# A change to a kernel

A Trainium2 kernel in raw Bass. Each change is traced through the code before it is run; then its result is given, and at the end why.

## The inputs

From the reference program:

~~~python
D_MODEL = 1024
BATCH = 1
SEQ = 256
DEPTH = 4
DEC_BATCH = 8
DEC_SEQ = 4
PAST_LEN = 2048
PAGE_SIZE = 128
N_MIXERS = 3
LAYER_MIXER = tuple(i % N_MIXERS for i in range(DEPTH))
N_GDN = LAYER_MIXER.count(0)
N_MLA = LAYER_MIXER.count(1)
N_MLSTM = LAYER_MIXER.count(2)
GDN_HEADS = D_MODEL // 128
GDN_DK = 128
GDN_DV = 128
GDN_CONV = 4
GDN_CHUNK = 64
GDN_QKV = GDN_HEADS * (2 * GDN_DK + GDN_DV)
GDN_Z = GDN_HEADS * GDN_DV
MLA_HEADS = D_MODEL // 128
MLA_NOPE = 128
MLA_ROPE = 64
MLA_V = 128
MLA_Q_RANK = 3 * D_MODEL // 8
MLA_KV_RANK = D_MODEL // 4
MLA_SCALE = (MLA_NOPE + MLA_ROPE) ** -0.5
ROPE_THETA = 10000.0
Q_BLOCK = 128
ML_HEADS = 4
ML_DK = D_MODEL // (2 * ML_HEADS)
ML_DV = D_MODEL // ML_HEADS
ML_CHUNK = 64
ML_QK = ML_HEADS * ML_DK
ML_V = ML_HEADS * ML_DV
D_FF = ((8 * D_MODEL // 3 + 127) // 128) * 128
EPS = 1e-6
kernel_name = 'hybrid_gdn_mla_mlstm_macaron_step'
~~~

The reference program's inputs, by name, type and shape:

~~~text
x_prompt: float32 [1, 256, 1024]
x_sample: float32 [8, 4, 1024]
state_gdn_S: float32 [2, 8, 8, 128, 128]
state_gdn_conv: float32 [2, 8, 3, 3072]
cache_mla_latent: float32 [1, 160, 128, 256]
cache_mla_rope: float32 [1, 160, 128, 64]
state_mlstm_C: float32 [1, 8, 4, 128, 256]
state_mlstm_n: float32 [1, 8, 4, 128]
state_mlstm_m: float32 [1, 8, 4]
page_table: int32 [8, 16]
norm_gains: float32 [4, 6, 1024]
w_ffn_up: float32 [4, 2, 1024, 5632]
w_ffn_down: float32 [4, 2, 2816, 1024]
gdn_w_in: float32 [2, 1024, 4112]
gdn_conv_w: float32 [2, 4, 3072]
gdn_a_log: float32 [2, 8]
gdn_dt_bias: float32 [2, 8]
gdn_norm_w: float32 [2, 128]
gdn_w_out: float32 [2, 1024, 1024]
mla_w_in: float32 [1, 1024, 704]
mla_q_norm: float32 [1, 384]
mla_kv_norm: float32 [1, 256]
mla_w_uq: float32 [1, 384, 1536]
mla_w_ukv: float32 [1, 256, 2048]
mla_w_out: float32 [1, 1024, 1024]
mlstm_w_in: float32 [1, 1024, 3080]
mlstm_i_bias: float32 [1, 4]
mlstm_f_bias: float32 [1, 4]
mlstm_w_out: float32 [1, 1024, 1024]
~~~

## The kernel

This version passes the check below. Parts that the changes do not touch are left out, as marked.

~~~python
from contextlib import ExitStack
import numpy as np
import concourse.bass as bass
from concourse import mybir
F32 = mybir.dt.float32
F32R = mybir.dt.float32r
I32 = mybir.dt.int32
ALU = mybir.AluOpType
ACT = mybir.ActivationFunctionType
AX = mybir.AxisListType
P = 128
D = 1024
KC = D // P
SEQ = 256
NB, NT = 8, 4
NS = NB * NT
T = SEQ + NS
# ... lines 18 to 23 left out
CH = 64
HG = 8
MH = 8
LH = 4
# ... lines 28 to 35 left out
UNIT = 2048
NRAW = 4
NSPL = 2
def tables():
    def pack(items):
        cols, at, n = [], {}, 0
# ... lines 42 to 47 left out
        return np.concatenate(cols, axis=1), at
# ... lines 49 to 67 left out
    seqcol = (np.arange(NS)[:, None] // NT == np.arange(NB)[None, :]).astype(np.float32)
    pickcol = np.zeros((P, 23), np.float32)
    pickcol[:, 15] = 1.0
    gdn += [("pickcol", pickcol), ("seq", np.tile(seqcol, (4, 1))), ("keep", rows(~start_g)), ("eye", np.eye(HG, dtype=np.float32)),
            ("pick", np.eye(HG, dtype=np.float32).reshape(HG, 2, 4).transpose(0, 2, 1).reshape(HG, 8))]
# ... lines 73 to 79 stand in the diff
    ang = (inv[:, None] * pos[None, :]).astype(np.float32)
    causal = np.where(i <= j, 0.0, NEG).astype(np.float32)
    own = np.full((NS, NB, NS), NEG, np.float32)
    for b in range(NB):
# ... lines 84 to 91 left out
SIGNALS = {
# ... lines 93 to 109 left out
        a_ev_a=40, a_ev_d=40, a_sp=8, a_spt=8, a_own_p=1, a_ce=1, a_wkt=4, a_cqn=3, a_ckv=1, a_cq_split=3, a_dve_seq=36,
        a_kr=1, a_q_cos=4, a_q=4, a_k=4, a_qz=1, a_qr2=1, a_olt=1, a_olf=2, a_s_hi=1,
        a_tok=1, a_pm=8, a_max=8, a_pn=8, a_o_low=8, a_o_split=1, a_own_m=1, a_own_s=1, a_smax=8,
        a_sol=8, a_cd=1, a_c=1, a_cb=2, a_po=1, a_so=1,
# ... lines 114 to 125 stand in the diff
DOWN_K = (6, 6, 5, 5)
NGAIN = DEPTH * 6 * KC
NCONV = 2 * 4 * (GQKV // P)
V_GAIN, V_CONV, V_GN = 0, NGAIN, NGAIN + NCONV
# ... lines 130 to 171 left out
def trunk(nc, a, subs):
# ... lines 173 to 187 left out
    def sem(name):
        name = place[here[0]][name][0] if name in place.get(here[0], {}) else name
        if name not in sems:
            sems[name] = ctx.enter_context(nc.semaphore(name))
        return sems[name]
    def before(name):
        return place[here[0]][name][1] if name in place.get(here[0], {}) else 0
    def once(eng, name, v):
        eng.wait_ge(sem(name), v + before(name))
    with ctx:
# ... lines 198 to 200 left out
        w_hi = [sb(f"w_hi{s}", [P, UNIT], F32R) for s in range(NSPL)]
        w_lo = [sb(f"w_lo{s}", [P, UNIT], F32R) for s in range(NSPL)]
        x = sb("x", [P, KC, T])
        xn_at = nc.sbuf_base
        xn_hi = sb("xn_hi", [P, KC, T], F32R)
        xn_lo = sb("xn_lo", [P, KC, T], F32R)
        base = sb("base", [P, 2 * P + CH])
        ident, swapped, ones = base[:, 0:P], base[:, CH:CH + P], base[:, P + CH:2 * P + CH]
        vec = sb("vec", [P, V_ALL])
        eps_t = sb("eps_t", [P, 4])
        rr = sb("rr", [P, 2, T])
# ... lines 212 to 217 stand in the diff
        mix_words = (nc.sbuf_usable_end - free_at) // 4
        def at(name, shape, word, dt=F32):
            assert word + int(np.prod(shape[1:])) <= mix_words, (name, mix_words)
            return nc.alloc_sbuf_tensor_at(name, shape, dt, offset=free_at + 4 * word)
# ... lines 222 to 227 left out
        hi_ready, lo_ready, unit_used = sem("hi_ready"), sem("lo_ready"), sem("unit_used")
# ... lines 229 to 238 left out
        def slot(u, i=0):
            return (u + sum(e + 2 <= u + (0 if isinstance(i, int) else 4) for e in entries)) % NSPL
# ... lines 241 to 248 left out
        def wview(buf, u):
            _, k, n = units[u]
            return buf[:, 0:k * n].rearrange("p (k n) -> p k n", k=k)
        def xin(t):
            return (y, sq, fbuf)[t][:].rearrange(("p k t -> p (k t)", "p a b t -> p (a b t)")[t == 2])[:, 0:D]
        def spread(buf, u):
            _, k, n = units[u]
# ... lines 256 to 262 left out
        def sp_unit(sp, u):
            if u >= NRAW:
                sp.wait_ge(lo_ready, u - NRAW + 1)
            if u == 0:
                sp.dma_start(wview(raw[0], 0)[:, 0:H], units[0][0][:, 0:H]).then_inc(sem("first_in"), 16)
                sp.dma_start(wview(raw[0], 0)[:, H:KC], units[0][0][:, H:KC]).then_inc(raw_in[0], 16)
                return
            sp.dma_start(wview(raw[u % NRAW], u), units[u][0]).then_inc(raw_in[u % NRAW], 16)
        def act_split(act, u, i=0):
# ... lines 272 to 275 left out
            if last_use > 0:
                act.wait_ge(unit_used, 4 * i + last_use)
# ... lines 278 to 292 left out
        def pe_unit(pe, u, outs, hi, lo, start, stop, i=0, ready=None, late=0, leave=None, first=0, middle=None):
            _, nk, n = units[u]
            pe.wait_ge(lo_ready, 4 * i + u + 1)
            wh, wl = wview(w_hi[slot(u, i)], u), wview(w_lo[slot(u, i)], u)
            for m, out in enumerate(outs):
                if late and m == 1:
                    pe.wait_ge(ln_done, late)
                elif middle is not None and m == 1:
                    middle()
                c = slice(m * P, min((m + 1) * P, n))
                for k in (*range(first, nk), *range(first)):
                    if ready is not None and m == 0:
                        ready(k)
                    st, sp_ = start and k == first, stop and k == (first - 1) % nk
                    pe.matmul(out, wh[:, k, c], hi(k), start=st, stop=False)
                    pe.matmul(out, wh[:, k, c], lo(k), start=False, stop=False)
                    last = pe.matmul(out, wl[:, k, c], hi(k), start=False, stop=sp_)
                if leave is not None and m == 0:
                    last.then_inc(half_used, 1)
                    pe_leave_part(pe, leave)
            last.then_inc(unit_used, 1)
# ... lines 314 to 358 left out
        def pe_filled(pe, u, bank, count, cols=T):
# ... lines 360 to 451 left out
        def pe_lead(pe, n):
# ... lines 453 to 457 left out
            def term(g, m, bank, hi, lo, stop):
                wh, wl = entry_weights(n, g)
# ... lines 460 to 532 left out
        def xn(part):
            return lambda k: part[:, k, :]
        def entry_weights(n, g):
            u = ubase[n] + g
            hi, lo = (second_hi, second_lo) if g else (w_hi[slot(u)], w_lo[slot(u)])
# ... lines 538 to 553 left out
        def pe_enter_unit(pe, n, outs, last_half_low=None):
            weights = [tuple(entry_weights(n, g)) for g in range(2)]
            for k in range(led(n), KC):
# ... lines 557 to 561 left out
                for g, out, c in outs:
                    hi, lo = weights[g]
# ... lines 564 to 600 left out
        def pe_out(pe, n, u0, hi, lo, ready, first=0):
# ... lines 602 to 611 left out
        def sp_ffn(sp, n):
            _, l, f = subs[n]
# ... lines 614 to 626 left out
        def pe_ffn(pe, n):
# ... lines 628 to 634 left out
            def pair(j, i, jj):
# ... lines 636 to 667 left out
        def act_ffn(act, n):
            u0, f0 = ubase[n], nffn[n] * PAIRS
            def pair(j, i, first=False, second=False):
# ... lines 671 to 700 left out
        def dve_ffn(dve, n):
            u0, f0 = ubase[n], nffn[n] * PAIRS
            def pair(j, i, first=False, second=False):
# ... lines 704 to 762 left out
        SP, PE, ACTE, DVE, POOL = {"ffn": sp_ffn}, {"ffn": pe_ffn}, {"ffn": act_ffn}, {"ffn": dve_ffn}, {}
        token_tiles = [(slice(0, P), a["x_prompt"][0, 0:P, :], a["y_prompt"][0, 0:P, :]),
                       (slice(P, 2 * P), a["x_prompt"][0, P:2 * P, :], a["y_prompt"][0, P:2 * P, :]),
                       (slice(SEQ, T), a["x_sample"].rearrange("b t d -> (b t) d"),
                        a["y_sample"].rearrange("b t d -> (b t) d"))]
        table = {k: v for k, (_, v) in TAB.items()}
        w = [0]
        def carve(name, shape):
            t = at(name, shape, w[0])
            w[0] += -(-int(np.prod(shape[1:])) // 8) * 8
            return t
        KDB = sq[0:NS, 4:8, :].rearrange("p k t -> p (k t)")[:, 0:NB * P].rearrange("p (b e) -> p b e", b=NB)
        if any(q[0] == "gdn" for q in subs):
# ... lines 776 to 788 left out
            CE, COLS = carve("g_ce", [P, 4, 18]), rr[:, 1, :]
# ... lines 790 to 845 left out
        smp = lambda v: v[..., SEQ:T]
        tile = lambda p: slice(p * P, (p + 1) * P)
        chunk = lambda p, e: slice(p * P + e * CH, p * P + e * CH + CH)
        LNB, GG, GB, SP_, AB = 0, 1, 2, 4, 6
# ... lines 850 to 852 left out
        DBANK, KQBANK, ZBANK, XBANK, XTBANK = ((2, 3), (4, 5)), (6, 7), (2, 6), (4, 5), (7, 3)
        TBANK, UBANK, WBANK = (1, 1, 1, 1, 1, 1, 4, 5), ((2, 4), (3, 7)), ((5, 6), (0, 2))
        SUBANK, QSBANK, AYBANK, OBANK = (4, 5), (2, 6), (3, 7), (2, 2, 4, 6, 3, 7)
        halves = lambda e: slice(e * CH, (e + 1) * CH)
        quarter = lambda q: slice(q * NS, (q + 1) * NS)
# ... lines 858 to 925 left out
                                   gt("seq")[:, :, None].to_broadcast([P, NB, P]), ALU.mult).then_inc(sem("g_ym"), 1)
# ... lines 927 to 1317 left out
        def act_gdn(act, n):
            gi, u0 = subs[n][2], ubase[n]
            by_token = lambda v: v.rearrange("p k (b t) -> p k b t", b=NB)
            def first_tap(i):
# ... lines 1322 to 1331 left out
                for k in range(2):
                    last = act.activation(cacc[:, slot_, k, 0:CW - 3], cbuf[:, slot_, k, 0:CW - 3], ACT.Copy,
                                          scale=vec[:, r + k:r + k + 1])
# ... lines 1335 to 1364 left out
            def first_high(g):
# ... lines 1366 to 1368 left out
                hi, _ = split_first(n, g)
# ... lines 1370 to 1379 left out
            def v_scaled(t):
                g, p = t // 4, t // 2 % 2
                once(act, "g_t", t + 1)
                for hh in range(4):
                    c = 8 * p + 4 * g + hh
                    last = act.activation(Vb[:, g, p, hh, :], psum[:, TBANK[t], hh * P:(hh + 1) * P], ACT.Copy,
                                          scale=CE[:, 0, c:c + 1])
# ... lines 1387 to 1446 left out
            seq, cnt = sem("g_act_seq"), [1]
# ... lines 1448 to 1471 left out
            def q_scaled(p):
                for g in range(2):
                    once(act, "g_qs", 2 * p + g + 1)
                    for hh in range(4):
                        c = 8 * p + 4 * g + hh
                        rows = slice(0, P) if p else halves(1 - g)
                        last = act.activation(O[rows, g, p, hh, :], psum[rows, QSBANK[g], hh * P:(hh + 1) * P], ACT.Copy,
                                              scale=CE[rows, 3, c:c + 1])
# ... lines 1480 to 1488 left out
            def normed(p, g):
                for hh in range(4):
                    c = 8 * p + 4 * g + hh
                    last = act.activation(O[:, g, p, hh, :], O[:, g, p, hh, :], ACT.Copy, scale=RO[:, c:c + 1])
                last.then_inc(sem("g_on"), 1)
# ... lines 1494 to 1533 left out
        def act_gates(act, part):
            seq = sem("g_act_seq")
# ... lines 1536 to 1559 left out
        def dve_gdn(dve, n):
            gi, u0 = subs[n][2], ubase[n]
            seq, cnt = sem("g_dve_seq"), [0]
# ... lines 1563 to 1601 left out
            dve.tensor_copy(smask_r[:], gt("smask")).then_inc(sem("g_tabr"), 1)
# ... lines 1603 to 1618 left out
            both = y[0:HG, SP_:SP_ + 2, :]
# ... lines 1620 to 1634 left out
                                      gt("eye")[:, None, :].to_broadcast([HG, 12, HG]), ALU.mult).then_inc(sem("g_egx"), 1)
# ... lines 1636 to 1695 left out
            def first_low(g):
                once(dve, "g_x", g + 1)
                hi, lo = split_first(n, g)
# ... lines 1699 to 1764 left out
            def gated(k):
                p, g = (None, None, 0, 0, 1, 1)[k], k % 2
                once(dve, "g_ot", max(k, 1) + 1)
                src = psum[:, OBANK[k], o_cols(k)]
# ... lines 1769 to 1841 left out
        def gates(dve, step):
            once(dve, "g_lnp", 1)
            once(dve, "g_alog", 1)
            both = y[0:HG, SP_:SP_ + 2, :]
# ... lines 1846 to 1853 left out
            dve.tensor_copy(gsm[:, 8:16, None], g4[:, :, NT - 1:NT]).then_inc(sem("g_gl"), 1)
            dve.tensor_tensor(rows8(GB), rows8(GG), rows8(LNB), ALU.add).then_inc(sem("g_rows"), 1)
        def gate_ends(dve):
# ... lines 1857 to 1861 left out
            dve.tensor_tensor(smp(ends).rearrange("h (b t) -> h b t", b=NB),
                              g4[:, :, NT - 1:NT].to_broadcast([HG, NB, NT]), g4, ALU.subtract).then_inc(sem("g_rows"), 1)
# ... lines 1864 to 1872 left out
        if any(q[0] == "mlstm" for q in subs):
            w[0] = 0
            LC = 256
# ... lines 1876 to 1889 stand in the diff
            nall, nout = carve("l_nall", [P, LH + NB * LH]), carve("l_nout", [LH + NB * LH, P])
            DN, RD, RS = carve("l_dn", [P, 2, LH]), carve("l_rd", [P, 2, LH]), carve("l_rs", [P, 3])
            gb, m0, mnew = carve("l_gb", [LH, 2]), carve("l_m0", [LH, NB]), carve("l_mnew", [LH, 1 + NB])
# ... lines 1893 to 1899 stand in the diff
            LFT = [lf[:, 512 * k:512 * k + 512].rearrange("p (h i) -> p h i", h=4) for k in range(4)]
            LFS = [lf[:, 2048 + P * g:2048 + P * g + P].rearrange("p (h i) -> p h i", h=4) for g in range(2)]
        def lt(name):
            o, n_, r = table["c_mlstm"][name]
            return ltab[0:r, o:o + n_]
        rows4 = lambda r: y[0:LH, r, :]
        LM, LWI, LNM, LWJ, LI, LB, LA, LMT = range(8)
# ... lines 1907 to 1917 stand in the diff
                sp_unit(sp, u)
            once(sp, "unit_used", u0)
            sp.dma_start(ltab[:], a["c_mlstm"]).then_inc(sem("l_tab_in"), 16)
# ... lines 1921 to 1932 left out
            for p in range(2):
                once(sp, "l_c_new", 16 * p + 16)
                for h in (2 * p, 2 * p + 1):
                    sp.dma_start(a["ml_C_s"][g, :, h].rearrange("b d e -> d b e"), Cin[h][:, :, 0:LC]
                                 ).then_inc(sem(("l_c0_saved", "l_c_out0")[h > 0]), 16)
# ... lines 1938 to 1940 left out
            for h in range(LH):
                sp.dma_start(a["ml_C_p"][g, 0, h], Cp[:, h, 0:LC]).then_inc(sem("l_c_out1"), 16)
# ... lines 1943 to 1954 left out
        def pool_mlstm(pool, n):
            once(pool, "l_qw", 1)
            pool.memset(QM[:], 0.0).then_inc(sem("l_zero"), 1)
            once(pool, "l_zero", 1)
# ... lines 1959 to 1972 stand in the diff
            once(pe, "l_tab_in", 80)
            pe.transpose(psum[:, 6, 0:NB * LH], nrow[:], ident[0:NB * LH, 0:NB * LH]).then_inc(sem("l_n_turned"), 1)
            for i in range(1, 8):
# ... lines 1976 to 1999 stand in the diff
            for h in (0, 1):
                ml_products(pe, h)
            o_tile(pe, n, 1, ())
# ... lines 2003 to 2027 left out
            pe.wait_ge(lo_ready, u0 + 14)
            wh, wl = wview(w_hi[slot(u0 + 13)], u0 + 13), wview(w_lo[slot(u0 + 13)], u0 + 13)
# ... lines 2030 to 2041 left out
            last.then_inc(unit_used, 1)
            once(pe, "l_nall", 1)
            pe.transpose(psum[0:LH + NB * LH, 7, 0:P], nall[:], ident).then_inc(sem("l_n_turned"), 1)
            pe_out(pe, n, u0 + 13, xn(xn_hi), xn(xn_lo), None, first=1)
# ... lines 2046 to 2071 stand in the diff
            wh, wl = wview(w_hi[slot(u)], u), wview(w_lo[slot(u)], u)
            out, c, pairs = psum[:, t % 2, 0:T], tile(t % 2), list(pairs)
            for k in range(KC):
                pe.matmul(out, wh[:, k, c], xn_hi[:, k, :], start=k == 0, stop=False)
                pe.matmul(out, wh[:, k, c], xn_lo[:, k, :], start=False, stop=False)
                last = pe.matmul(out, wl[:, k, c], xn_hi[:, k, :], start=False, stop=k == KC - 1)
                if k == KC - 1:
                    last.then_inc(unit_used if t % 2 else sem("l_zt"), 1)
                if k in ((1, 4, 7), (2, 6), (1, 5))[max(t - 5, 0)] and pairs:
                    ml_update(pe, pairs.pop(0))
        def ml_samples(pe):
            once(pe, "l_n0", 1)
            once(pe, "l_tabr", 1)
            bank = psum[:, 6, :]
            pe.matmul(bank[:, 0:NS], identL[:], smaskL[:], start=True, stop=False)
            for h in range(LH):
# ... lines 2088 to 2116 stand in the diff
                pe.matmul(psum[quarter(h), 7, 0:LC + 1], WSs[quarter(h), :], lvs[quarter(h), :], start=True, stop=False)
            once(pe, "l_qm", 1)
            for h in range(LH):
                once(pe, f"l_c_in{h}", 16)
            for b in range(NB):
                for h in range(LH):
                    last = pe.matmul(psum[quarter(h), 7, 0:LC + 1], QM[:, h, b, :], Cin[h][:, b, :], start=False,
                                     stop=b == NB - 1)
# ... lines 2125 to 2138 stand in the diff
                once(pe, "l_w", 4)
                once(pe, "l_st", 4)
                once(pe, "l_ones", 1)
            else:
# ... lines 2143 to 2149 left out
            last.then_inc(sem("l_num"), 1)
        def ml_keys_turned(pe, p):
# ... lines 2152 to 2154 left out
            last.then_inc(sem("l_kt"), 1)
        def ml_state(pe, h):
# ... lines 2157 to 2159 left out
            last.then_inc(sem("l_cp"), 1)
        def ml_turned(pe, k):
# ... lines 2162 to 2167 left out
            else:
                once(pe, "l_hs", 1)
                once(pe, "l_f", 1)
                for e in range(2):
                    last = pe.transpose(psum[:, 4, tile(e)], Hs[:, tile(e)], ident)
            last.then_inc(sem("l_ot"), 1)
# ... lines 2174 to 2191 stand in the diff
                    act.wait_ge(seq, before("l_act_seq") + 1)
                    act.activation(tmp4(2), tmp4(1), ACT.Ln, bias=ones[0:LH, 0:1]).then_inc(sem("l_lnp"), 1)
                elif i == 2:
                    act_split(act, u0 + 5)
# ... lines 2196 to 2202 stand in the diff
                else:
                    act.wait_ge(unit_used, u0 + 10 + t // 2)
                act.activation(lo[:, t, :], psum[:, t % 2, 0:T], ACT.Copy).then_inc(sem("l_o"), 1)
            def o_sigmoid(j):
# ... lines 2207 to 2211 left out
                act.activation(v, v, ACT.Sigmoid).then_inc(sem("l_sg"), 1)
            def weights(h):
                once(act, "l_d", h + 1)
                src = psum[:, 2 + h % 2, :]
                act.activation(WST[:, h, 0:SEQ], src[:, 0:SEQ], ACT.Exp, bias=LCOL[:, h:h + 1])
                act.activation(WST[:, h, SEQ:384], src[:, SEQ:384], ACT.Exp, bias=LCOL[:, LH + h:LH + h + 1]
                               ).then_inc(sem("l_w"), 1)
            def normed(it):
                once(act, "l_r", it + 1)
                for h in range(LH):
                    act.activation(Hn[:, it, h, :], psum[:, NBANK[it][h], 0:LC], ACT.Copy, scale=RD[:, it, h:h + 1]
# ... lines 2223 to 2230 stand in the diff
            weights(2)
            weights(3)
            act_split(act, u0 + 11)
            act.preload_act_table_set("sigmoid_and_others")
            o_sigmoid(0)
            once(act, "l_r_s", 1)
            act.activation(Hs[:], psum[:, 7, 0:LC], ACT.Copy, scale=RS[:, 2:3]).then_inc(sem("l_hs"), 1)
# ... lines 2238 to 2246 left out
            for h in range(LH):
                once(act, "l_cp", h + 1)
                act.activation(Cp[:, h, :], psum[:, CBANK[h], 0:LC + 1], ACT.Copy).then_inc(sem("l_cpe"), 1)
            o_sigmoid(2)
            def high(k):
                it, g = l_item(k)
                once(act, "l_f", k + 1)
                src, cols = (LFS[g], slice(SEQ, T)) if it is None else (LFT[2 * it + g], tile(it))
                act.activation(xn_hi[:, 4 * g:4 * g + 4, cols], src, ACT.Copy).then_inc(sem("l_o_hi"), 1)
            act.wait_ge(unit_used, u0 + 13)
# ... lines 2257 to 2262 left out
            for i in range(H):
# ... lines 2264 to 2269 left out
                if i == 0:
                    act.preload_act_table_set("natural_log_exp_and_others")
                    once(act, "l_n_turned", 2)
                    act.activation(nout[:], psum[0:LH + NB * LH, 7, 0:P], ACT.Copy).then_inc(sem("l_n_out"), 1)
# ... lines 2274 to 2276 left out
        def dve_mlstm(dve, n):
            u0 = ubase[n]
            seq, cnt = sem("l_dve_seq"), [0]
            def step(ins):
                cnt[0] += 1
                ins.then_inc(seq, 1)
                dve.wait_ge(seq, before("l_dve_seq") + cnt[0])
            def kq_normed(i):
                dve.wait_ge(unit_used, u0 + i + 2)
                dst = lkq[:, (LH + 2 * i) % (2 * LH):(LH + 2 * i) % (2 * LH) + 2, :]
# ... lines 2287 to 2292 stand in the diff
                else:
                    dve.wait_ge(unit_used, u0 + 13)
                dve.tensor_tensor(lo[:, t, :], psum[:, t % 2, 0:T], rr[:, 0, :], ALU.mult).then_inc(sem("l_o_last"), 1)
            dve_split(dve, u0 + 2)
            dve.memset(lv[:, :, :, LC:LC + 1], 1.0)
            dve.memset(lvs[:, LC:LC + 1], 1.0).then_inc(sem("l_ones"), 1)
# ... lines 2299 to 2305 stand in the diff
            kq_normed(0)
            dve.tensor_tensor(rows4(LI), psum[0:LH, 4, 0:T], rr[0:LH, 0, :], ALU.mult)
            step(dve.tensor_tensor(tmp4(0), psum[32:32 + LH, 4, 0:T], rr[32:32 + LH, 0, :], ALU.mult))
            dve.tensor_scalar(rows4(LI), rows4(LI), gb[:, 0:1], None, ALU.add)
            step(dve.tensor_scalar(tmp4(0), tmp4(0), gb[:, 1:2], None, ALU.add))
            dve.scalar_tensor_tensor(out=tmp4(1), in0=tmp4(0), scalar=-1.0, in1=tmp4(0), op0=ALU.mult,
                                     op1=ALU.max).then_inc(sem("l_abs"), 1)
# ... lines 2313 to 2315 left out
            last.then_inc(sem("l_n0"), 1)
            for i in range(8):
# ... lines 2318 to 2321 left out
                if i == 1:
# ... lines 2323 to 2336 left out
                    dve.tensor_copy(mnew[:, 1:], sq3(rows4(LMT))[:, :, NT - 1]).then_inc(sem("l_m_new"), 1)
                    dve.tensor_tensor(sq3(rows4(LWI)), m0[:, :, None].to_broadcast([LH, NB, NT]), sq3(rows4(LM)), ALU.subtract)
                    dve.tensor_tensor(rows4(LWJ)[:, 0:SEQ], rows4(LA)[:, 0:SEQ],
                                      rows4(LM)[:, SEQ - 1:SEQ].to_broadcast([LH, SEQ]), ALU.subtract)
# ... lines 2341 to 2360 stand in the diff
                                             ).then_inc(sem("l_c_new"), 1)
            def scores(h):
                once(dve, "l_kk", h + 1)
                once(dve, "l_w", h + 1)
                dve.tensor_tensor(WST[:, h, :], psum[:, 4 + h % 2, 0:384], WST[:, h, :], ALU.mult).then_inc(sem("l_st"), 1)
# ... lines 2366 to 2375 left out
            def keys(p):
                once(dve, "l_kt", p + 1)
                dve.tensor_tensor(LKD[:, p], psum[:, 2 + p, :].rearrange("q (h e) -> q h e", h=LH),
# ... lines 2379 to 2389 stand in the diff
            once(dve, "l_ns", 1)
            step(dve.tensor_copy(RS[:, 0:1], psum[:, 7, LC:LC + 1]))
            inverse_of(RS[:, 0:1], LCOL[:, EMCOL + 8:EMCOL + 9], RS[:, 2:3], "l_r_s")
            updated(range(0, 6))
# ... lines 2394 to 2404 left out
            def gated(k):
# ... lines 2406 to 2414 left out
                ins.then_inc(sem("l_f"), 1)
            def low(k):
                it, g = l_item(k)
                once(dve, "l_o_hi", k + 1)
                src, cols = (LFS[g], slice(SEQ, T)) if it is None else (LFT[2 * it + g], tile(it))
                dve.tensor_tensor(xn_lo[:, 4 * g:4 * g + 4, cols], src, xn_hi[:, 4 * g:4 * g + 4, cols].bitcast(F32),
                                  ALU.subtract).then_inc(sem("l_o_split"), 1)
# ... lines 2422 to 2441 left out
            last.then_inc(sem("l_nall"), 1)
# ... lines 2443 to 2497 left out
        LSLOTS, RSLOTS = 4, 3
# ... lines 2499 to 2507 left out
        def sp_mla(sp, n):
# ... lines 2509 to 2518 left out
            for b in range(NB):
# ... lines 2520 to 2525 left out
                for half in range(2):
                    at0 = b * NP + half * 8
                    _, found = nc.values_load_multi_w_load_instructions(
# ... lines 2529 to 2546 left out
        def pool_mla(pool, n):
# ... lines 2548 to 2550 left out
            for b in range(NB):
# ... lines 2552 to 2556 left out
                for half in range(2):
                    at0 = b * NP + half * 8
                    _, found = nc.values_load_multi_w_load_instructions(
# ... lines 2560 to 2565 left out
        def pe_mla(pe, n):
# ... lines 2567 to 2570 left out
            wh, wl = wview(w_hi[slot(u)], u), wview(w_lo[slot(u)], u)
# ... lines 2572 to 2598 left out
            for i in range(4):
# ... lines 2600 to 2606 left out
                wh, wl = wview(w_hi[slot(u)], u), wview(w_lo[slot(u)], u)
# ... lines 2608 to 2717 left out
        def pages_turned(pe, b):
            once(pe, f"a_lat_in{b % LSLOTS}", 16 * NP * (b // LSLOTS + 1))
            for f in range(10):
# ... lines 2721 to 2725 left out
                for j in range(4):
                    if f < 8:
                        src = page_at(b % LSLOTS, f // 2 * 4 + j)[:, f % 2 * P:(f % 2 + 1) * P]
                    else:
                        r = (f - 8) * 8 + 2 * j
                        src = ropes[b % RSLOTS][:, r:r + 2, :].rearrange("p j r -> p (j r)")
# ... lines 2732 to 2813 left out
        def act_mla(act, n):
            u0 = ubase[n]
            seq, cnt = sem("a_act_seq"), [0]
# ... lines 2817 to 2997 left out
            def masked(h):
                once(dve, "a_sc_done", h + 1)
                if h > 0:
                    once(dve, "a_p_turned", h)
                dve.tensor_tensor(pm, psum[:, 5, 0:384], at_("causal"), ALU.add).then_inc(sem("a_pm"), 1)
                once(dve, "a_pm", h + 1)
                dve.tensor_reduce(stat[:, 6:7], pm[:, 0:P], AX.X, ALU.max)
                step(dve.tensor_reduce(stat[:, 7:8], pm[:, P:384], AX.X, ALU.max))
                dve.tensor_scalar(stat[:, 0:2], stat[:, 6:8], -SCALE, None, ALU.mult).then_inc(sem("a_max"), 1)
# ... lines 3007 to 3081 left out
        for src, r0, cnt in ((a["norm_gains"].rearrange("l n (k p) -> (l n k) p", p=P), V_GAIN, NGAIN),
                             (a["gdn_conv_w"].rearrange("g j (k p) -> (g j k) p", p=P), V_CONV, NCONV),
                             (a["gdn_norm_w"], V_GN, 2),
                             (a["mla_q_norm"].rearrange("g (k p) -> (g k) p", p=P), V_QN, QR // P),
                             (a["mla_kv_norm"].rearrange("g (k p) -> (g k) p", p=P), V_KVN, KVR // P)):
# ... lines 3087 to 3289 left out
~~~

## The check

Each version is built for the chip and then run in the instruction-level simulator with its race detector on. The run must end, and the outputs must be finite and agree with the reference within bounds. A version can fail by a data race, a semaphore race, a deadlock, NaN or inf, wrong values, a read of memory that it has not written, or a refusal by the build. The simulator fills memory that was never written with NaN and refuses most reads of bytes that still belong to an earlier tile.

## Change 1, to the kernel above

~~~diff
--- before.py
+++ after.py
@@ -73,7 +73,8 @@
     tri = add(j <= i)
     mls = [("mask", np.concatenate([tri, 0 * tri, tri], axis=1)), ("smask", add(same_seq & (st_k <= st_i))),
            ("keep", rows(~start_m)), ("drop", rows(np.where(start_m, NEG, 0.0))),
-           ("eye", np.eye(LH, dtype=np.float32)), ("seq", np.tile(seqcol, (4, 1)))]
+           ("eye", np.eye(LH, dtype=np.float32)), ("seq", np.tile(seqcol, (4, 1))), ("both", np.eye(P, LH) + np.eye(P, LH, -32)),
+           ("pair", np.repeat([[1.0, 0.0], [0.0, 0.0]], (2 * NS, 2 * NS), axis=0))]
     half = ROPE // 2
     inv = (10000.0 ** (-np.arange(half, dtype=np.float32) / half)).astype(np.float32)
     pos = np.where(tok < SEQ, tok, PAST + (tok - SEQ) % NT).astype(np.float32)
@@ -114,12 +115,12 @@
     ),
     "mlstm": dict(
         l_tab_in=80, l_c_in0=16, l_c_in1=16, l_c_in2=16, l_c_in3=16, l_c_out0=48, l_c_out1=64, l_rows_out=64,
-        l_n_turned=2, l_col=1, l_sk=1, l_d=4, l_kk=4, l_ns=1, l_num=2, l_kt=2, l_cp=4, l_u=32, l_ot=5, l_zt=4,
-        l_kq=4, l_v=4, l_o=6, l_o_normed=3, l_o_last=2, l_act_seq=1, l_lnp=1, l_lwi=1, l_colx=1, l_ws=1, l_w=4, l_hs=1, l_hn=8, l_cpe=4, l_sg=4,
-        l_o_hi=6, l_n_out=1, l_c0_saved=16,
-        l_dve_seq=18, l_tabr=1, l_ones=1, l_abs=1, l_m_new=1, l_pre_rows=1, l_n0=1, l_vs=4, l_colc=1, l_qw=1, l_st_s=1,
-        l_kd_s=1, l_st=4, l_kd=2, l_r_s=1, l_r=2, l_c_new=32, l_nall=1, l_f=6, l_o_split=6,
-        l_zero=1, l_qm=1, l_vm=1,
+        l_n_turned=2, l_col=1, l_sk=1, l_sk3=1, l_d=4, l_kk=4, l_ns=1, l_num=2, l_kt=2, l_cp=4, l_u=32, l_ot=5, l_zt=4, l_v_turned=4,
+        l_kq=4, l_v=4, l_v3_hi=4, l_o=6, l_o_normed=3, l_o_last=2, l_act_seq=1, l_lnp=1, l_lwi=1, l_colx=1, l_ws=1, l_w=4, l_hs=1, l_hn=8, l_cpe=4, l_sg=4,
+        l_o_hi=6, l_n_out=1, l_c0_saved=16, l_k3_hi=2,
+        l_dve_seq=18, l_tabr=1, l_ones=1, l_abs=1, l_m_new=1, l_pre_rows=1, l_n0=1, l_vt=4, l_vs=4, l_v3=4, l_colc=1, l_qw=1, l_st_s=1,
+        l_k3f=1, l_k3=1, l_rows_hi=1, l_rows_low=1, l_rows=1, l_zeroed=1, l_st=4, l_kd=2, l_r_s=1, l_r=2, l_c_new=32, l_nall=1, l_f=6, l_o_split=6,
+        l_zero=1, l_qm=1, l_k3m=4,
     ),
 }
 MIXERS = ("gdn", "mla", "mlstm")
@@ -212,6 +213,7 @@
         y = sb("y", [P, KC, T])
         sq_at = nc.sbuf_base
         sq = sb("sq", [P, KC, T])
+        fbuf_at = nc.sbuf_base
         fbuf = sb("fbuf", [P, 2, 2, T])
         psum = ctx.enter_context(nc.psum_tensor("psum", [P, 8, 512], F32))
         free_at = -(-nc.sbuf_base // 64) * 64
@@ -1876,14 +1878,22 @@
             lkq = carve("l_kq", [P, 2 * LH, T])
             lv, lvs = carve("l_v", [P, 2, LH, LC + 1]), carve("l_vs", [P, LC + 1])
             lo = carve("l_o", [P, 2 * LH, T])
+            ltab_at = w[0]
             ltab = carve("l_tab", [P, TAB["c_mlstm"][0].shape[1]])
             Cin = [nc.alloc_sbuf_tensor_at("l_c0", [P, NB, LC + 1], F32, offset=sq_at)]
             Cin += [carve(f"l_c{h}", [P, NB, LC + 1]) for h in range(1, LH)]
+            qm_at = w[0]
             QM, qw = carve("l_qm", [P, LH, NB, NS]), carve("l_qw", [P, LH, NS])
-            Vm = carve("l_vm", [P, NB, LC + 1])
+            K3m = [nc.alloc_sbuf_tensor_at(f"l_k3m{q}", [P, NB, P], F32R, offset=free_at + 4 * at_word)
+                   for q, at_word in enumerate((w[0], w[0] + NB * P, qm_at))]
+            w[0] += 2 * NB * P
             WST, WSs = carve("l_w", [P, LH, 384]), carve("l_ws", [P, NS])
             Hs = carve("l_hs", [P, LC])
-            LKD, LKDs = carve("l_kd", [P, 2, LH, P]), carve("l_kds", [P, P])
+            kd_at = free_at + 4 * w[0]
+            LKD = carve("l_kd", [P, 2, LH, P])
+            both_rows = nc.alloc_sbuf_tensor_at("l_bothr", [32 + LH, 384], F32R, offset=kd_at)
+            K3f = nc.alloc_sbuf_tensor_at("l_k3f", [NS, LH, P], F32, offset=kd_at + 4 * 384)
+            K3 = nc.alloc_sbuf_tensor_at("l_k3", [P, LH, P], F32R, offset=fbuf_at)
             Cp = carve("l_cp", [P, LH, LC + 1])
             LCOL = carve("l_col", [P, 158])
             nrow = carve("l_nrow", [NB * LH, P])
@@ -1893,7 +1903,12 @@
             identL = nc.alloc_sbuf_tensor_at("l_identr", [P, P], F32R, offset=free_at + 4 * w[0])
             maskL = nc.alloc_sbuf_tensor_at("l_maskr", [P, 384], F32R, offset=free_at + 4 * (w[0] + P))
             smaskL = nc.alloc_sbuf_tensor_at("l_smaskr", [P, NS], F32R, offset=free_at + 4 * (w[0] + P + 384))
-            w[0] += P + 384 + NS
+            bothL = nc.alloc_sbuf_tensor_at("l_bothsel", [P, LH], F32R, offset=free_at + 4 * (w[0] + P + 384 + NS))
+            w[0] += P + 384 + NS + 8
+            LC2 = LC + 2
+            V3 = [nc.alloc_sbuf_tensor_at(f"l_v3{h}", [P, LC2], F32R, offset=free_at + 4 * (w[0] if h == 3 else ltab_at + (LC2 + 6) * h))
+                  for h in range(LH)]
+            w[0] += LC2 + 6
             assert w[0] <= mix_words, (w[0], mix_words)
             Hn = y[:].rearrange("p k t -> p (k t)")[:, 0:2048].rearrange("p (i h e) -> p i h e", i=2, h=LH)
             lf = lkq[:].rearrange("p k t -> p (k t)")
@@ -1907,11 +1922,12 @@
         LNT = LI
         tmp4 = lambda r: fbuf[0:LH, r // 2, r % 2, :]
         sq3 = lambda v: smp(v).rearrange("p (b t) -> p b t", b=NB)
-        ACOL, WJCOL, EMCOL = 0, 9, 18
-        WB = lambda: LCOL[:, 27:155].rearrange("p (h t) -> p h t", h=LH)
+        ACOL, WJCOL, EMCOL, W3COL, WBCOL = 0, 9, 17, 26, 30
+        WB = lambda: LCOL[:, WBCOL:WBCOL + LH * NS].rearrange("p (h t) -> p h t", h=LH)
         NBANK, CBANK, LOBANK = ((2, 3, 4, 5), (4, 5, 2, 3)), (4, 5, 2, 3), (4, 2, 6, 5, 3, 6)
         l_item = lambda k: ((0, 1, None)[k % 3], k // 3)
-        updated_state = lambda q: (2 * (q // (2 * NB)) + q % 2, q // 2 % NB)
+        updated_state = lambda q: (q // NB, q % NB)
+        k3_place = lambda h: K3m[h % 3]
         def sp_mlstm(sp, n):
             g, u0 = subs[n][2], ubase[n]
             for u in range(u0, u0 + NRAW):
@@ -1959,14 +1975,25 @@
             for b in range(NB):
                 last = pool.tensor_copy(QM[:, :, b, NT * b:NT * b + NT], qw[:, :, NT * b:NT * b + NT])
             last.then_inc(sem("l_qm"), 1)
-            once(pool, "l_vs", 4)
             pool.wait_ge(r_ready, 2 * n + 1)
-            pool.tensor_tensor(Vm[:], lvs[:, None, :].to_broadcast([P, NB, LC + 1]),
-                               lt("seq")[:, :, None].to_broadcast([P, NB, LC + 1]), ALU.mult).then_inc(sem("l_vm"), 1)
-            for j in range(3):
+            def masked(h):
+                pool.tensor_tensor(k3_place(h)[0:96], K3[0:96, h, None, :].bitcast(F32).to_broadcast([96, NB, P]),
+                                   lt("seq")[0:96, :, None].to_broadcast([96, NB, P]), ALU.mult).then_inc(sem("l_k3m"), 1)
+            def normed(j):
                 once(pool, "l_o", 2 * j + 2)
                 v = lo[:, 2 * j:2 * j + 2, :]
                 pool.tensor_tensor(v, v, rr[:, 0:1, :].to_broadcast([P, 2, T]), ALU.mult).then_inc(sem("l_o_normed"), 1)
+            once(pool, "l_k3", 1)
+            once(pool, "l_k3_hi", 2)
+            masked(0)
+            masked(1)
+            normed(0)
+            once(pool, "l_ns", 1)
+            masked(2)
+            normed(1)
+            once(pool, "l_u", NB)
+            masked(3)
+            normed(2)
         def pe_mlstm(pe, n):
             u0 = ubase[n]
             pe_enter(pe, n, [(0, psum[:, m, 0:T], tile(m)) for m in range(2)] + [(1, psum[0:32 + LH, 4, 0:T], slice(0, 32 + LH))])
@@ -1976,24 +2003,15 @@
                 if 2 <= i < 6:
                     once(pe, "l_kq", i - 1)
                 elif i >= 6:
-                    once(pe, "l_v", i - 5)
-                    once(pe, "l_vs", i - 5)
-                u, b = u0 + 1 + i, 2 * (i % 2)
-                if i < 4:
-                    pe_unit(pe, u, [psum[:, b, 0:T], psum[:, b + 1, 0:T]], xn(xn_hi), xn(xn_lo), True, True)
-                else:
-                    pe.wait_ge(lo_ready, u + 1)
-                    wh, wl = wview(w_hi[slot(u)], u), wview(w_lo[slot(u)], u)
-                    for t, (cols, _, _) in enumerate(token_tiles):
-                        out = psum[0:cols.stop - cols.start, b + t // 2, (t % 2) * LC:(t % 2 + 1) * LC]
-                        for k in range(KC):
-                            pe.matmul(out, xn_hi[:, k, cols], wh[:, k, :], start=k == 0, stop=False)
-                            pe.matmul(out, xn_hi[:, k, cols], wl[:, k, :], start=False, stop=False)
-                            last = pe.matmul(out, xn_lo[:, k, cols], wh[:, k, :], start=False, stop=k == KC - 1)
-                    last.then_inc(unit_used, 1)
+                    once(pe, "l_vt", i - 5)
+                b = 2 * (i % 2)
+                pe_unit(pe, u0 + 1 + i, [psum[:, b, 0:T], psum[:, b + 1, 0:T]], xn(xn_hi), xn(xn_lo), True, True)
                 if i == 3:
                     ml_columns(pe, n)
+                elif i >= 5:
+                    ml_values_turned(pe, i - 5)
             o_tile(pe, n, 0, ())
+            ml_values_turned(pe, LH - 1)
             ml_samples(pe)
             for h in (0, 1):
                 ml_decays(pe, h)
@@ -2046,26 +2064,34 @@
         def ml_columns(pe, n):
             once(pe, "l_pre_rows", 1)
             pe.wait_ge(r_ready, 2 * n + 1)
-            for p in range(2):
-                pe.matmul(psum[:, 7, 155 + p:156 + p], rr[0:1, 0, tile(p)], ones[0:1, 0:1], start=True, stop=True)
-            for h in range(LH):
-                pe.matmul(psum[quarter(h), 7, 157:158], smp(rr[0:1, 0, :]), ones[0:1, 0:1], start=True, stop=True)
-            for r, row in enumerate((LA, LWJ, LNT)):
-                c = 9 * r
+            for row, c in ((LA, ACOL), (LWJ, WJCOL), (LNT, EMCOL)):
                 for p in range(2):
                     pe.transpose(psum[:, 7, c + 4 * p:c + 4 * p + 4], rows4(row)[:, tile(p)], ident[0:LH, 0:LH])
-                for h in range(LH):
+                for h in range(LH if c != WJCOL else 0):
                     pe.matmul(psum[quarter(h), 7, c + 8:c + 9], smp(rows4(row)), lt("eye")[:, h:h + 1], start=True, stop=True)
+            for q in range(4):
+                pe.matmul(psum[quarter(q), 7, W3COL:W3COL + LH], smp(rows4(LWJ)), lt("eye"), start=True, stop=True)
             once(pe, "l_lwi", 1)
             for h in range(LH):
-                last = pe.matmul(psum[:, 7, 27 + NS * h:27 + NS * h + NS], lt("eye")[:, h:h + 1].to_broadcast([LH, P]),
+                last = pe.matmul(psum[:, 7, WBCOL + NS * h:WBCOL + NS * h + NS], lt("eye")[:, h:h + 1].to_broadcast([LH, P]),
                                  smp(rows4(LWI)), start=True, stop=True)
             last.then_inc(sem("l_col"), 1)
+        def ml_values_turned(pe, h):
+            once(pe, "l_vt", h + 1)
+            if h > 0:
+                once(pe, "l_v", h)
+                once(pe, "l_vs", h)
+                once(pe, "l_v3", h)
+            for e in range(2):
+                src = lo[:, 2 * h + e, :]
+                for t in range(2):
+                    pe.transpose(psum[:, 4, t * LC + e * P:t * LC + e * P + P], src[:, tile(t)], ident)
+                last = pe.transpose(psum[0:NS, 5, e * P:(e + 1) * P], smp(src), ident)
+            last.then_inc(sem("l_v_turned"), 1)
         def o_tile(pe, n, t, pairs):
             u = ubase[n] + 9 + t // 2
             if t < 2:
-                once(pe, "l_v", 3)
-                once(pe, "l_vs", 3)
+                once(pe, "l_vt", 3)
             else:
                 once(pe, "l_o", t - 1)
             pe.wait_ge(lo_ready, u + 1)
@@ -2088,29 +2114,34 @@
                 pe.matmul(bank[quarter(h), 0:NS], lt("eye")[:, h:h + 1].to_broadcast([LH, NS]), smp(rows4(LNM)),
                           start=False, stop=True)
             for h in range(LH):
-                pe.matmul(bank[quarter(h), NS:2 * NS], smp(lkq[:, h, :]), smp(lkq[:, LH + h, :]), start=True, stop=True)
+                last = pe.matmul(bank[quarter(h), NS:2 * NS], smp(lkq[:, h, :]), smp(lkq[:, LH + h, :]), start=True, stop=True)
+            last.then_inc(sem("l_sk"), 1)
+            once(pe, "l_colc", 1)
             for h in range(LH):
-                last = pe.matmul(bank[quarter(h), 2 * NS:2 * NS + P], smp(lkq[:, h, :]), ident, start=True, stop=True)
-            last.then_inc(sem("l_sk"), 1)
+                last = pe.transpose(psum[0:NS, 7, tile(h)], smp(lkq[:, h, :]), ident)
+            last.then_inc(sem("l_sk3"), 1)
         def ml_decays(pe, h):
             if h < 2:
-                once(pe, "l_v", 4)
-                once(pe, "l_vs", 4)
+                once(pe, "l_vt", 4)
+                once(pe, "l_rows", 1)
             else:
                 once(pe, "l_w", h - 1)
             bank = psum[:, 2 + h % 2, :]
-            one = lt("eye")[:, h:h + 1].to_broadcast([LH, P])
             pe.matmul(bank[:, 0:384], identL[:], maskL[:], start=True, stop=False)
-            pe.matmul(bank[:, 0:SEQ], one, rows4(LNM)[:, 0:SEQ], start=False, stop=False)
-            pe.matmul(bank[:, SEQ:384], one, rows4(LNM)[:, P:SEQ], start=False, stop=True).then_inc(sem("l_d"), 1)
+            pe.matmul(bank[:, 0:384], bothL[0:32 + LH, h:h + 1].to_broadcast([32 + LH, P]), both_rows[:], start=False, stop=True
+                      ).then_inc(sem("l_d"), 1)
         def ml_products(pe, h):
             if h >= 2:
                 once(pe, "l_st", h - 1)
+            else:
+                once(pe, "l_v", 4)
+                once(pe, "l_vs", 4)
+                once(pe, "l_v3", 4)
             bank = psum[:, 4 + h % 2, :]
             pe.matmul(bank[:, 0:SEQ], lkq[:, h, 0:P], lkq[:, LH + h, 0:SEQ], start=True, stop=True)
             pe.matmul(bank[:, SEQ:384], lkq[:, h, P:SEQ], lkq[:, LH + h, P:SEQ], start=True, stop=True).then_inc(sem("l_kk"), 1)
         def ml_sample_num(pe):
-            once(pe, "l_colc", 1)
+            once(pe, "l_k3f", 1)
             once(pe, "l_st_s", 1)
             once(pe, "l_ones", 1)
             for h in range(LH):
@@ -2125,14 +2156,15 @@
             last.then_inc(sem("l_ns"), 1)
         def ml_update(pe, j):
             if j == 0:
-                once(pe, "l_kd_s", 1)
-                once(pe, "l_vm", 1)
+                once(pe, "l_st_s", 1)
                 once(pe, "l_hs", 1)
-            else:
-                once(pe, "l_c_new", 2 * j)
             for q in (2 * j, 2 * j + 1):
                 h, b = updated_state(q)
-                pe.matmul(psum[:, 6 + q % 2, 0:LC + 1], LKDs[quarter(h), :], Vm[quarter(h), b, :], start=True, stop=True
+                if b == 0:
+                    once(pe, "l_k3m", h + 1)
+                if q >= 2:
+                    once(pe, "l_c_new", q - 1)
+                pe.matmul(psum[:, 6 + q % 2, 0:LC2], k3_place(h)[0:96, b, :], V3[h][0:96, :], start=True, stop=True
                           ).then_inc(sem("l_u"), 1)
         def ml_num(pe, it):
             if it == 0:
@@ -2174,18 +2206,19 @@
         def act_mlstm(act, n):
             u0 = ubase[n]
             seq = sem("l_act_seq")
+            def values(h):
+                once(act, "l_v_turned", h + 1)
+                act.activation(lv[:, :, h, 0:LC], psum[:, 4, :].rearrange("p (t e) -> p t e", t=2), ACT.Copy).then_inc(sem("l_v"), 1)
+                for q in range(2):
+                    act.activation(V3[h][quarter(q), 0:LC], psum[0:NS, 5, 0:LC], ACT.Copy)
+                act.activation(V3[h][0:96, LC:LC2], lt("pair")[0:96], ACT.Copy).then_inc(sem("l_v3_hi"), 1)
             act_split(act, u0 + 3)
             act_root(act, 2 * n)
             for i in range(1, 8):
                 if i not in (1, 3):
                     act_split(act, u0 + i + 2)
-                if i >= 4:
-                    act.wait_ge(unit_used, u0 + i + 2)
-                    once(act, "l_colc", 1)
-                    for t in range(2):
-                        last = act.activation(lv[:, t, i - 4, 0:LC], psum[:, 2 * (i % 2), t * LC:t * LC + LC], ACT.Copy,
-                                              scale=LCOL[:, 155 + t:156 + t])
-                    last.then_inc(sem("l_v"), 1)
+                if i >= 5:
+                    values(i - 5)
                 if i == 1:
                     once(act, "l_abs", 1)
                     act.activation(tmp4(1), tmp4(1), ACT.Exp, scale=-1.0).then_inc(seq, 1)
@@ -2196,7 +2229,8 @@
                     once(act, "l_pre_rows", 1)
                     act.activation(smp(rows4(LWI)), smp(rows4(LWI)), ACT.Exp).then_inc(sem("l_lwi"), 1)
                 elif i == 5:
-                    act.activation(LCOL[:, WJCOL:27], LCOL[:, WJCOL:27], ACT.Exp).then_inc(sem("l_colx"), 1)
+                    once(act, "l_colc", 1)
+                    act.activation(LCOL[:, WJCOL:WBCOL], LCOL[:, WJCOL:WBCOL], ACT.Exp).then_inc(sem("l_colx"), 1)
             def o_copy(t):
                 if t % 2 == 0:
                     once(act, "l_zt", t // 2 + 1)
@@ -2223,8 +2257,12 @@
                                    ).then_inc(sem("l_hn"), 1)
             act_split(act, u0 + 10)
             o_copy(0)
+            values(LH - 1)
             once(act, "l_sk", 1)
             act.activation(WSs[:], psum[:, 6, 0:NS], ACT.Exp, bias=LCOL[:, 8:9]).then_inc(sem("l_ws"), 1)
+            once(act, "l_k3f", 1)
+            act.activation(K3[0:NS], K3f[:], ACT.Copy).then_inc(sem("l_k3_hi"), 1)
+            act.activation(K3[quarter(2)], K3f[:], ACT.Copy).then_inc(sem("l_k3_hi"), 1)
             weights(0)
             weights(1)
             o_copy(1)
@@ -2287,6 +2325,12 @@
                 dve.scalar_tensor_tensor(out=dst, in0=psum[:, 2 * (i % 2):2 * (i % 2) + 2, 0:T], scalar=P ** -0.5 if i < 2 else 1.0,
                                          in1=rr[:, 0:1, :].to_broadcast([P, 2, T]), op0=ALU.mult, op1=ALU.mult
                                          ).then_inc(sem("l_kq"), 1)
+            def values_small(h):
+                once(dve, "l_v_turned", h + 1)
+                dve.tensor_copy(lvs[quarter(h), 0:LC], psum[0:NS, 5, 0:LC]).then_inc(sem("l_vs"), 1)
+                once(dve, "l_v3_hi", h + 1)
+                dve.tensor_tensor(V3[h][quarter(2), 0:LC], psum[0:NS, 5, 0:LC], V3[h][0:NS, 0:LC].bitcast(F32), ALU.subtract
+                                  ).then_inc(sem("l_v3"), 1)
             def o_last(t):
                 if t == 6:
                     once(dve, "l_zt", 4)
@@ -2299,7 +2343,9 @@
             once(dve, "l_tab_in", 80)
             dve.tensor_copy(identL[:], ident)
             dve.tensor_copy(maskL[:], lt("mask"))
-            dve.tensor_copy(smaskL[:], lt("smask")).then_inc(sem("l_tabr"), 1)
+            dve.tensor_copy(smaskL[:], lt("smask"))
+            dve.tensor_copy(bothL[:], lt("both")).then_inc(sem("l_tabr"), 1)
+            dve.memset(both_rows[:].bitcast(F32), 0.0).then_inc(sem("l_zeroed"), 1)
             dve_split(dve, u0 + 3)
             dve.wait_ge(unit_used, u0 + 2)
             dve.wait_ge(r_ready, 2 * n + 1)
@@ -2341,20 +2387,30 @@
                     dve.tensor_tensor(sq3(rows4(LWJ)), sq3(rows4(LA)),
                                       sq3(rows4(LM))[:, :, NT - 1:NT].to_broadcast([LH, NB, NT]), ALU.subtract
                                       ).then_inc(sem("l_pre_rows"), 1)
+                    once(dve, "l_zeroed", 1)
+                    dve.tensor_copy(both_rows[0:LH, 0:SEQ], rows4(LNM)[:, 0:SEQ]).then_inc(sem("l_rows_hi"), 1)
+                    once(dve, "l_rows_hi", 1)
+                    dve.tensor_tensor(both_rows[32:32 + LH, 0:SEQ], rows4(LNM)[:, 0:SEQ], both_rows[0:LH, 0:SEQ].bitcast(F32),
+                                      ALU.subtract).then_inc(sem("l_rows_low"), 1)
+                    once(dve, "l_rows_low", 1)
+                    dve.tensor_copy(both_rows[:, SEQ:384], both_rows[:, P:SEQ].bitcast(F32)).then_inc(sem("l_rows"), 1)
                 elif i == 4:
                     once(dve, "l_col", 1)
-                    dve.tensor_copy(LCOL[:], psum[:, 7, 0:158]).then_inc(sem("l_colc"), 1)
+                    dve.tensor_copy(LCOL[:], psum[:, 7, 0:WBCOL + LH * NS]).then_inc(sem("l_colc"), 1)
                     once(dve, "l_colc", 1)
                     once(dve, "l_kq", 2)
                     dve.tensor_tensor(qw[:], smp(lkq[:, LH:2 * LH, :]), WB(), ALU.mult).then_inc(sem("l_qw"), 1)
                 if i >= 4:
+                    h = i - 4
                     dve.wait_ge(unit_used, u0 + i + 2)
-                    dve.tensor_scalar(lvs[quarter(i - 4), 0:LC], psum[0:NS, 2 * (i % 2) + 1, 0:LC], LCOL[0:NS, 157:158], None,
-                                      ALU.mult).then_inc(sem("l_vs"), 1)
+                    dve.tensor_tensor(lo[:, 2 * h:2 * h + 2, :], psum[:, 2 * (i % 2):2 * (i % 2) + 2, 0:T],
+                                      rr[:, 0:1, :].to_broadcast([P, 2, T]), ALU.mult).then_inc(sem("l_vt"), 1)
+                if i >= 5:
+                    values_small(i - 5)
             def updated(qs):
                 for q in qs:
                     h, b = updated_state(q)
-                    c = 27 + NS * h + NT * b + NT - 1
+                    c = WBCOL + NS * h + NT * b + NT - 1
                     once(dve, "l_u", q + 1)
                     dve.scalar_tensor_tensor(out=Cin[h][:, b, :], in0=Cin[h][:, b, :], scalar=LCOL[:, c:c + 1],
                                              in1=psum[:, 6 + q % 2, 0:LC + 1], op0=ALU.mult, op1=ALU.add
@@ -2379,11 +2435,15 @@
                                   LCOL[:, WJCOL + LH * p:WJCOL + LH * p + LH, None].to_broadcast([P, LH, P]), ALU.mult
                                   ).then_inc(sem("l_kd"), 1)
             dve_split(dve, u0 + 10)
+            values_small(LH - 1)
+            once(dve, "l_colx", 1)
+            once(dve, "l_sk3", 1)
+            dve.tensor_tensor(K3f[:], psum[0:NS, 7, :].rearrange("p (h e) -> p h e", h=LH),
+                              LCOL[0:NS, W3COL:W3COL + LH, None].to_broadcast([NS, LH, P]), ALU.mult).then_inc(sem("l_k3f"), 1)
             once(dve, "l_ws", 1)
-            once(dve, "l_colx", 1)
             dve.tensor_tensor(WSs[:], psum[:, 6, NS:2 * NS], WSs[:], ALU.mult).then_inc(sem("l_st_s"), 1)
-            dve.tensor_scalar(LKDs[:], psum[:, 6, 2 * NS:2 * NS + P], LCOL[:, WJCOL + 8:WJCOL + 9], None, ALU.mult
-                              ).then_inc(sem("l_kd_s"), 1)
+            once(dve, "l_k3_hi", 1)
+            dve.tensor_tensor(K3[quarter(1)], K3f[:], K3[0:NS].bitcast(F32), ALU.subtract).then_inc(sem("l_k3"), 1)
             for h in range(LH):
                 scores(h)
             dve_split(dve, u0 + 11)
~~~

### Trace

1. Hunks in order.
- Table: adds "both" [128,4] and "pair" [128,2] to c_mlstm.
- SIGNALS: adds l_sk3, l_v_turned, l_v3_hi, l_k3_hi, l_vt, l_v3, l_k3f, l_k3, l_rows*, l_zeroed, l_k3m; drops l_kd_s, l_vm.
- `fbuf_at` recorded.
- Carve: K3m[0..1] new, K3m[2] on QM, both_rows and K3f on LKD, K3 on fbuf; Vm, LKDs removed.
- bothL new; V3[0..2] on ltab, V3[3] new.
- Columns: EMCOL 17, W3COL 26, WBCOL 30; new `updated_state`.
- Pool: `masked`, `normed`.
- PE: all units through `pe_unit`; `ml_columns` rewritten; `ml_values_turned` (banks 4, 5); `o_tile` waits l_vt; `ml_samples` transposes into bank 7; `ml_decays` uses both_rows; `ml_products`, `ml_sample_num`, `ml_update` waits changed.
- ACT: `values` reads banks 4 and 5; l_colx range; K3 copies.
- DVE: `values_small` reads bank 5; bothL, both_rows; LCOL copy; lo staging with l_vt; K3f, K3 low part.

2. Counts. l_v_turned: i=5,6,7 plus `LH - 1` gives 4. l_vt: i=4..7, 4. l_v, l_v3_hi, l_vs, l_v3: once per head, 4. l_k3_hi 2, l_k3m 4. l_rows_hi, l_rows_low, l_rows and l_zeroed use `once`, not `step`, so l_dve_seq stays 18. All agree with SIGNALS.

3. Columns of bank 7. ACOL 0..8, WJCOL 9..16, EMCOL 17..25, W3COL 26..29, WB 30..157. WBCOL + LH*NS = 30+128 = 158, the width of LCOL. Every column has a PE writer over 128 partitions. The Exp range `WJCOL:WBCOL` = 9..29 includes W3COL, and `EMCOL + 8` = 25 follows the new constant. Consistent.

4. Bank 5 in the value path. PE: `pe.transpose(psum[0:NS, 5, e * P:(e + 1) * P], smp(src), ident)` for e=0,1, then l_v_turned. These are partitions 0..31, quadrant 0, columns 0..255.
ACT for h=0: `once(act, "l_v_turned", 1)`, a copy from bank 4 (l_v), then for q=0,1 `act.activation(V3[h][quarter(q), 0:LC], psum[0:NS, 5, 0:LC], ACT.Copy)`, then the pair copy with l_v3_hi.
DVE for h=0: `once(dve, "l_v_turned", h + 1)`, then immediately `dve.tensor_copy(lvs[quarter(h), 0:LC], psum[0:NS, 5, 0:LC])`.
Are the two readers ordered? DVE waits `l_v3_hi` only after that copy, ahead of the subtract. ACT's `values` waits only on l_v_turned and never on l_vs. Earlier in DVE's iteration i=5 the printed waits are `unit_used >= u0+7` and l_v_turned 1, both raised by PE. The left-out lines at the top of that loop date from before `values` existed; their content is not printed.
The Trainium skill, page "PSUM — Partial Sum Buffer", states that any two engines on one bank and quadrant at once raise PSUM_COLLISION. It includes a ScalarE read against a VectorE read, whether or not the columns differ. Before the change ACT read bank `2*(i%2)` and DVE read bank `2*(i%2)+1`, so they were apart. Now both read bank 5, quadrant 0, the same 256 columns, released by one increment. Nothing printed orders them, for h=0..3. This is a bank conflict at the first value head.

5. Reuse of banks 4 and 5 by PE. For h>0 it waits l_v h, l_vs h, l_v3 h. l_v3 h follows `once(dve, "l_v3_hi", h + 1)`, which covers ACT's bank 5 reads. For h=0, bank 4 last held the gates, read by DVE before l_vt 1 through `step`, and PE waits l_vt 1. `ml_products` waits all three at 4. That closes the writes; step 4 is between readers.

6. Banks 0..3. Unit i=4 writes banks 0,1 after l_kq 3; i=5 banks 2,3 after l_kq 4; i=6 after l_vt 1; i=7 after l_vt 2. `o_tile` 0 and 1 wait l_vt 3; `ml_decays` waits l_vt 4 for banks 2,3. Each matches the last DVE reader.

7. lo as staging. Head h fills lo[2h:2h+2]. `o_copy(0)` writes lo[:,0] after l_zt 1, which PE raises in `o_tile(0)` after the transposes of head 0; matmuls complete in program order according to the Trainium skill page "TensorE: Matmul & The Clock Gate". lo[:,6:8] is read by `ml_values_turned(3)` and overwritten much later by `o_last`. Ordered.

8. V3 on ltab. Offsets are 0, 264, 528, each 258 wide, ending at 786. "mask" has 384 columns, "smask" 32, then keep and drop, T=288 wide if `rows` spans T, ending at 992. eye, seq, both and pair lie beyond 786. The widths come from `add` and `rows`, whose definitions are left out. V3[0] is written after l_v_turned 1, which follows l_vt 1, l_col and l_pre_rows, so after the readers of keep, drop and the masks, if those sit before l_pre_rows in the left-out lines. V3 rows 0..63, 64..95 and columns 256..257 are all written before `ml_update` reads [0:96, 0:258].

9. Banks 6 and 7 in the sample path. PE waits l_colc before transposing into bank 7, covering the DVE copy. `ml_sample_num` waits l_k3f before overwriting bank 7. Bank 6: ACT reads after l_sk, DVE after l_ws, PE rewrites after l_st_s and l_hs. `q >= 2` waits l_c_new q-1: q=2 waits 1 (bank 6 from q=0), q=31 waits 30 (bank 7 from q=29). Correct.

10. K3 and K3m. ACT writes K3 rows 0..31 and 64..95, DVE rows 32..63 after l_k3_hi 1; Pool waits l_k3 1 and l_k3_hi 2. Products: hi·Vhi, lo·Vhi, hi·Vlo; the pair column is 1 on rows 0..63, giving hi+lo. `masked(2)` overwrites QM after l_ns. `masked(3)` reuses K3m[0] after l_u 8, the last head-0 matmul. K3 takes 512 words of fbuf's 1152.
SP's store waits `l_c_new` 16 for heads 0,1 and 32 for 2,3; with q // NB these are q 0..15 and 16..31, which fits.

11. LKD over both_rows and K3f. both_rows uses words 0..383, K3f 384..895. `keys` runs on DVE after `scores`, which follow l_w 4 and so all `ml_decays` reads; it also follows the wait l_k3_hi 1. ACT's second K3f read precedes `weights(0)` on ACT's FIFO queue, and DVE waits l_w. Those reads are closed by those waits.

12. Legality. The new subtract in `values_small` has one PSUM input and one SBUF input. The K3 subtract has both SBUF inputs at partition 0; the both_rows subtract likewise. Pool touches SBUF only. `dve.memset(both_rows[:].bitcast(F32), 0.0)` writes F32 into bytes later consumed as float32r, and rows 4..31 of columns 0..255 keep that writer; the Trainium skill does not say whether the build objects, so this stays open. Space: Vm (2056 words) and LKDs (128) go, 2048+8+264 arrive, a growth of about 136 words plus table columns; the total cannot be formed.

13. Weighing. A build refusal from step 12 is possible but not shown by any printed line. The unordered ScalarE and VectorE reads of bank 5, quadrant 0, in step 4 exist on every run and are reached at head 0. The forecast is a data race in the form of a PSUM bank conflict between `values` and `values_small`.

Verdict before the run: it fails with a data race (chance of passing: 27 in 100).

### Result

The version failed with a data race.

~~~text
PsumBankConflict: PSUM bank conflict (core 0): Activation READ(psum) and the earlier DVE READ(psum) both use PSUM bank 5, partitions 0-31, and nothing orders them: the earlier instruction is DVE instruction #1187 and engine Activation is only synchronized with DVE instructions through #1184.
Prior Instruction I-24494 : DVE TensorCopy wait:S[mix13]>=11 out=[dt.float32@l_vs_122_set:[[257, 32], [1, 256]]] in=[dt.float32@psum_set+2560:[[4096, 32], [1, 256]]]  update:S[mix42]++1
Current Instruction I-21148 : ACT Activation out=[dt.float32r@l_v30_156_set:[[258, 32], [1, 256]]] in=[dt.float32@psum_set+2560:[[4096, 32], [1, 256]], 0, 1, 0] func=ActivationFunctionType.Copy 
~~~

## Trying a fix

Step 4 found this. ACT's `V3[h][quarter(q), 0:LC]` copy and DVE's earlier `lvs` TensorCopy (#1187, while ACT knows DVE only through #1184) share bank 5, partitions 0-31. DVE must wait for `l_v3_hi` ahead of both its reads; that wait stands one line too late.

~~~diff
--- before.py
+++ after.py
@@ -2328,6 +2328,6 @@
             def values_small(h):
                 once(dve, "l_v_turned", h + 1)
+                once(dve, "l_v3_hi", h + 1)
                 dve.tensor_copy(lvs[quarter(h), 0:LC], psum[0:NS, 5, 0:LC]).then_inc(sem("l_vs"), 1)
-                once(dve, "l_v3_hi", h + 1)
                 dve.tensor_tensor(V3[h][quarter(2), 0:LC], psum[0:NS, 5, 0:LC], V3[h][0:NS, 0:LC].bitcast(F32), ALU.subtract
                                   ).then_inc(sem("l_v3"), 1)
~~~

`l_v3_hi` reaches h + 1 after both ACT copies from bank 5, so neither DVE read can meet them. The next head's ACT reads follow through `l_v3` and `l_v_turned`. No count or space changes, and ACT's `values` waits on no semaphore raised by `values_small` of the same head, so no cycle arises. The risk is a later fault now exposed: the float32r zeros of `both_rows`, the overlay of V3 on the table, or numerical bounds. Chance of passing: 70 in 100.

The patched version passed the check.

The pass confirms that waiting for `l_v3_hi` first orders the two readers of bank 5, with no count, layout or value fault left for the check; the patched version was not run on a chip. It cures the fault. It also keeps DVE's `lvs` copy from running beside ACT's copy from bank 4, which the rule allows. "DVE must wait for `l_v3_hi` ahead of both its reads" is too strong: ACT waiting for `l_vs` before its bank 5 copies would order them too.

## Why change 1 failed

The rule comes from the Trainium skill, page "PSUM — Partial Sum Buffer": two engines on one bank and 32-partition quadrant at once collide, a ScalarE read against a VectorE read included. The earlier kernel had ACT on bank `2 * (i % 2)` and DVE on bank `2 * (i % 2) + 1`, so their reads of one value unit never shared a bank. The fault is one that a run on a chip could meet: the page reports status 1004 and wrong read data when such accesses overlap.

The trace in hindsight. The forecast was right, and step 4 decided it. The open doubt of step 12, the F32 memset on `both_rows`, is settled for the build and the simulator: the patched version keeps that line and passes. Step 8 rested on the left-out widths from `add` and `rows`, and step 11 on the left-out call site of `keys`. The patched version leaves both layouts unchanged, so the simulator accepts them; this settles nothing about the chip. Step 4 noted left-out lines in the DVE loop; the message shows they gave no order.

To carry over. When a change makes two of TensorE, ScalarE and VectorE access the same PSUM bank and quadrant, reads included, check that waits on completion, direct or through another engine, order every such pair of accesses. A shared wait on the TensorE producer orders neither reader against the other.
